# A change to a kernel

A Trainium2 kernel in raw Bass. Each change is traced through the code before it is run; then its result is given, and at the end why.

## The inputs

From the reference program:

~~~python
D_MODEL = 1024
BATCH = 1
SEQ = 256
DEPTH = 1
D_MIX = D_MODEL
D_POOL = D_MIX // 2
D_ATTN = D_MIX - D_POOL
POOL_WINDOWS = (2, 4, 8, 16)
N_POOL_GROUPS = len(POOL_WINDOWS)
POOL_GROUP_DIM = D_POOL // N_POOL_GROUPS
HEAD_DIM = 64
N_HEADS = D_ATTN // HEAD_DIM
DILATION_PAIRS = ((128, 1), (512, 4), (2048, 16))
Q_BLOCK = 128
D_PROJ_IN = D_POOL + 3 * D_ATTN
D_FF = 2816
N_MOD = 9
EPS = 1e-6
DEPTH_2 = 2
N_MIXERS = 2
N_HEADS_2 = D_MODEL // HEAD_DIM
MIX_WIDTH = N_HEADS_2 * HEAD_DIM
N_KV_A = max(1, N_HEADS_2 // 8)
N_KV_B = max(1, N_HEADS_2 // 4)
WINDOW = 128
MOBA_BLOCK = 256
MOBA_TOPK = 3
MOBA_Q_CHUNK = 16
ROPE_THETA = 10000.0
NORM_EPS = 1e-5
NEG = -1e30
N_LAYERS_A = (DEPTH_2 + 1) // 2
N_LAYERS_B = DEPTH_2 // 2
IN_A = 2 * MIX_WIDTH + 2 * N_KV_A * HEAD_DIM
IN_B = 2 * MIX_WIDTH + 2 * N_KV_B * HEAD_DIM
_drawn_inputs = setup_inputs
def setup_inputs(seed=0):
    out = dict(first_inputs(seed))
    for name, value in second_inputs(seed + 1).items():
        if name != "x":
            out[name + "_2"] = value
    return out
def setup_inputs(seed=0):
    import zlib
    import numpy as np
    out = dict(_drawn_inputs(seed))
    spreads = {}
    factors = {'b_ada': 2.69,
     'g_ffn1': 7.367,
     'g_mix': 4.872,
     'pool_scale': 5.284,
     'g_ffn2': 7.279,
     'norm_g_2': 8.0,
     'sinks_a_2': 5.317,
     'final_g_2': 2.943}
    for name, (base, spread) in spreads.items():
        noise = np.random.default_rng([zlib.crc32(name.encode()), seed]).standard_normal(out[name].shape)
        drawn = base * np.exp(spread * noise) if base else spread * noise
        out[name] = jnp.asarray(drawn.astype(out[name].dtype))
    for name, factor in factors.items():
        out[name] = (out[name] * factor).astype(out[name].dtype)
    return out
~~~

## The kernel

This version passes the check below. Parts that the changes do not touch are left out, as marked.

~~~python
from contextlib import ExitStack
import numpy as np
import concourse.bass as bass
from concourse import mybir
F32 = mybir.dt.float32
F32R = mybir.dt.float32r
ALU = mybir.AluOpType
ACT = mybir.ActivationFunctionType
AX_X = mybir.AxisListType.X
P = 128
S = 256
D = 1024
DC = D // P
F = 2816
UC = 256
# ... lines 16 to 22 left out
MOD_UNITS = 9 * D // UC
MOD_START = 2 * D // UC
SW = 384
C_IDENT, C_ROT, C_DIST, C_MULT, C_WIN, C_CAUSAL = 0, 128, 256, 640, 1024, 1408
C_COS, C_SIN, C_COUNT, C_END = 1792, 2048, 2304, 2368
# ... lines 28 to 51 left out
MIX_NORM = {"pool": 1, "window": 4, "causal": 5}
STAT = {4: 3, 5: 4}
def mixer_plan():
    u, p, r, h, g, y, z = 3 * FB, 0, 0, 0, 0, 0, 0
    mods = 20
    plans = {}
    for name in ("pool", "window", "causal"):
# ... lines 59 to 67 stand in the diff
            for i in range(1, 4):
                order += [f"Q{i}", f"TPV{i - 1}", "ROTQ", f"Z{i}", f"SC{i}"]
            order += ["OUTA", "OUTC", "TPV3", "OUTB", "OUT1", "OUT2", "OUT3"]
        for what in order:
# ... lines 72 to 109 left out
        for st, after in zip(steps, steps[1:]):
# ... lines 111 to 118 left out
ADA_SLOT = {a: 1 if 9 <= a < 19 else a % 2 for a in range(MOD_START, MOD_UNITS)}
ADA_SLOT.update({a: (0, 2, 1)[(a - 19) % 3] for a in BY_ROWS})
def macc_slot(a):
    return a - 10 if 10 <= a < 19 else a - 34 if a >= 34 else None
def ada_landings(a):
# ... lines 124 to 129 stand in the diff
FFN_UNIT = (0, 3 * FB + 12)
FFN_NORM = (0, 2)
RESIDUAL = {1: 0, 2: 1, 3: 2, 5: 3}
def build(nc, x, c, w_ada, b_ada, g_ffn1, w1_gate, w1_up, w1_down, g_mix, w_in, w_pool, pool_scale, w_out,
          g_ffn2, w2_gate, w2_up, w2_down, g_final, norm_g_2, w_in_a_2, sinks_a_2, w_in_b_2, w_out_2,
          final_g_2, shape_consts, out):
    with ExitStack() as ctx:
        def sb(name, shape, dt=F32):
            return ctx.enter_context(nc.sbuf_tensor(name, shape, dt))
        def sem(name):
            return ctx.enter_context(nc.semaphore(name))
# ... lines 141 to 143 left out
        ada = sb("ada", [P, 2, DC, UC])
        macc = sb("macc", [P, 2, UC])
# ... lines 146 to 154 left out
        xo = sb("xo", [P, 2, D])
# ... lines 156 to 171 left out
        biasT = sb("biasT", [P, 72])
        gainT = sb("gainT", [P, 60])
        cpad = sb("cpad", [P, DC, 32])
        mod = sb("mod", [P, 72])
        coefA = sb("coefA", [P, 3, DC])
        gate_h = sb("gate_h", [P, 2, DC])
        sinks = sb("sinks", [P, 16])
        fgain = sb("fgain", [P, D])
        tiny = sb("tiny", [P, 4])
# ... lines 181 to 186 stand in the diff
        esink = sb("esink", [P, 4, 2])
        rden = sb("rden", [P, 4, 2])
        fss = sb("fss", [P, 2, 4])
        fst = sb("fst", [P, 3, 2])
        acc = [ctx.enter_context(nc.psum_tensor(f"acc{i}", [P, 512], F32)) for i in range(4)]
        sc = [ctx.enter_context(nc.psum_tensor(f"sc{i}", [P, 512], F32)) for i in range(2)]
        tp0 = ctx.enter_context(nc.psum_tensor("tp0", [P, 512], F32))
        stat = ctx.enter_context(nc.psum_tensor("stat", [P, 512], F32))
        tp = [tp0, acc[2]]
        rot_ps = sc[0]
# ... lines 197 to 205 stand in the diff
        rcol_ps = stat[:, S + 8:S + 10]
        plain_sq = [tmp[:, m, 0:S] for m in range(4)] + [pw[:, m, 0:S] for m in range(2)] + [og[:, m] for m in range(2)]
        sz_flat, q_flat = sz[:, :, :].rearrange("p b n -> p (b n)"), qraw[:, :, :].rearrange("p b n -> p (b n)")
# ... lines 209 to 222 left out
        hidden = tmp[:, 2:4, 0:S]
        hid_hi = [hhi, yhi[:, 0:2]]
# ... lines 225 to 230 stand in the diff
        lo_done = sem("lo_done")
        ffn_used = sem("ffn_used")
# ... lines 233 to 239 left out
        row_done = sem("row_done")
        ada_in = [sem(f"ada_in{s}") for s in range(3)]
        set_done = sem("set_done")
# ... lines 243 to 247 left out
        macc_done = sem("macc_done")
        halved = sem("halved")
        mod_cols = sem("mod_cols")
        mod_done = sem("mod_done")
# ... lines 252 to 312 left out
        w_ada_v = by_chunk(w_ada[0])
# ... lines 314 to 331 left out
        def _(sp):
            def load_unit(u, view, add=0, reps=None):
                if u >= NS or reps is not None:
                    sp.wait_ge(lo_done, u - NS + 1 + (3 * reps if reps is not None else 0))
                sp.dma_start(raw[:, u % NS, :].rearrange("p (c n) -> p c n", c=view.shape[1]),
                             view).then_inc(landed[u % NS], 16)
            def load_ada(a, reps=None):
                col = a * UC if reps is None else reps * UC + a * UC
                last = slot_before(a)
# ... lines 341 to 349 stand in the diff
            sp.dma_start(rowsB[52:60, :], c.rearrange("a (k p) -> (a k) p", p=P)).then_inc(rows_in, 16)
            sp.dma_start(rowsB[0:8, :], g_ffn1.rearrange("a (k p) -> (a k) p", p=P)).then_inc(rows_in, 16)
            sp.dma_start(rowsA, b_ada.rearrange("a (k p) -> (a k) p", p=P)).then_inc(rows_in, 16)
            for n, a in enumerate(START_ORDER):
                if n == 7:
                    load_unit(0, ffn_w[0][0][:, :, 0:UC])
                if n >= 4:
                    sp.wait_ge(row_done, n - 3)
                sp.dma_start(start_slots[n % 4], w_ada_v[:, :, a * UC:(a + 1) * UC]).then_inc(ada0_in[n % 4], 16)
            sp.wait_ge(row_done, 5)
            load_unit(1, ffn_w[0][1][:, :, 0:UC])
            for f in range(2):
                base = FFN_UNIT[f]
                gate, up, down = ffn_w[f]
                if f == 1:
# ... lines 365 to 367 left out
                    sp.wait_ge(sm_read, 4)
                    sp.dma_start(fgain[:, :], final_g_2.rearrange("(a n) -> a n", a=1).to_broadcast([P, D])
                                 ).then_inc(late_in, 16)
                    sp.dma_start(sinks[:, :], sinks_a_2.to_broadcast([P, 16])).then_inc(late_in, 16)
# ... lines 372 to 374 left out
                if first:
                    sp.wait_ge(row_done, 6)
                    load_unit(2, gate[:, :, UC:2 * UC])
                    load_unit(3, up[:, :, UC:2 * UC])
                    sp.wait_ge(row_done, MOD_START)
# ... lines 380 to 382 left out
                for start, end in ((1, 4), (4, FB - 1)) if first else ((0, 4), (4, FB - 1)):
# ... lines 384 to 390 left out
                    if end == 4 and first:
                        sp.dma_start(consts[:, P:C_END], shape_consts[:, P:C_END]).then_inc(tables_in, 16)
# ... lines 393 to 398 left out
                if first:
                    sp.dma_start(wpool[:, :, :], w_pool[0].rearrange("g c d -> c g d")).then_inc(wpool_in, 16)
# ... lines 401 to 415 left out
            for j in range(4):
                if j < 3:
                    sp.wait_ge(res_out, j + 1)
                else:
                    sp.wait_ge(last_out, 1)
                sp.dma_start(out[0].rearrange("(b p) n -> p b n", p=P)[:, :, j * UC:(j + 1) * UC],
                             xo[:, :, j * UC:(j + 1) * UC]).then_inc(out_sent, 16)
            sp.wait_ge(out_sent, 64)
        @block.gpsimd
        def _(pool):
            steps = [0]
            def link(ins):
                steps[0] += 1
                ins.then_inc(pool_step, 1)
                pool.wait_ge(pool_step, steps[0])
            def product(a, reps=None):
                to = ada[:, ADA_SLOT[a]]
                pool.wait_ge(ada_in[ADA_SLOT[a]], ada_landings(a) + (16 * reps if reps is not None else 0))
                nc.gpsimd.tensor_tensor(to, to, c_mul, ALU.mult).then_inc(prod_done, 1)
            def add_squares(k):
                for m in range(1, 4):
                    pool.wait_ge(sq_done, DC * k + m + 1)
                    if m > 1:
                        pool.wait_ge(sqs_done, 3 * (k - 1) + m - 1)
                    first = sq[:, 0] if m == 1 else std[:, :]
                    nc.gpsimd.tensor_tensor(std[:, :], first, sq[:, m], ALU.add).then_inc(sqs_done, 1)
            nc.gpsimd.memset(ones[:, :], 1.0).then_inc(set_done, 1)
            nc.gpsimd.memset(pw[:, :, :], 0.0).then_inc(set_done, 1)
            nc.gpsimd.memset(cpad[:, :, :], 0.0).then_inc(set_done, 1)
            pool.wait_ge(c_done, 1)
            product(8)
# ... lines 447 to 449 left out
            def bias(h):
                slope = 2.0 ** (-8.0 * (h + 1) / 8)
                link(nc.gpsimd.tensor_scalar(alibi_at[h], consts[:, C_DIST:C_DIST + SW], -slope, None, ALU.mult))
                nc.gpsimd.tensor_tensor(alibi_at[h], alibi_at[h], consts[:, C_MULT:C_MULT + SW],
                                        ALU.add).then_inc(alibi_done, 1)
            def pooling(g):
                src = tmp[:, g]
                own = tmp[:, g, 8:8 + S]
                for i in range(g + 1):
                    to = pw[:, i % 2]
# ... lines 460 to 496 left out
        def _(act):
            def high(u, reps=None, by=None):
# ... lines 499 to 501 left out
                act.wait_ge(landed[u % NS], n + 16 * reps if reps is not None else n)
                nc.scalar.activation(whi[:, u % NS], raw[:, u % NS], ACT.Copy).then_inc(hi_done, 1)
# ... lines 504 to 520 left out
            def input_high(k, chunks=range(DC)):
                for m in chunks:
                    act.wait_ge(res_done, DC * (3 if k == 4 else 5) + m + 1)
                    nc.scalar.activation(nhi[:, m], hT[:, m], ACT.Copy, scale=input_gain(k, m)).then_inc(nhi_done, 1)
# ... lines 525 to 536 left out
            def job(st):
# ... lines 538 to 546 left out
                elif kind == "K":
                    to = kd[:, 2 * i:2 * i + 2] if mixer == "pool" else kraw[:, :, :]
# ... lines 549 to 556 left out
                elif kind == "KV":
                    nc.scalar.activation(kraw[:, 0], bank[:, 0:S], ACT.Copy).then_inc(k_out, 1)
# ... lines 559 to 580 left out
                if kind == "W":
                    act.wait_ge(job_out, st["p"] + 1)
                    nc.scalar.activation(yhi[:, 2 * i:2 * i + 2], kraw[:, :, :], ACT.Copy).then_inc(yhi_done, 1)
# ... lines 584 to 588 left out
            def duplicate(st):
                act.wait_ge(rope_done, st["r"] + 1)
                for half in range(2):
                    for src in range(2):
                        if st["mixer"] == "window":
                            to, of = kd[64 * half:64 * half + 64, src], kraw[64 * src:64 * src + 64, 0]
                        else:
                            to, of = kd[64 * half:64 * half + 64, src::2], kraw[64 * src:64 * src + 64, :]
# ... lines 597 to 614 left out
            def probabilities(st, n):
                h = st["h"] + n
                act.wait_ge(tp_done, h + 1)
                nc.scalar.activation(probT[:, h % 2], tp[h % 2][:, 0:SW], ACT.Copy).then_inc(pt_done, 1)
            def outputs(st):
                probabilities(st, 2)
                probabilities(st, 3)
                for n in range(2):
                    g = st["g"] + n
                    act.wait_ge(og_done, g + 1)
                    nc.scalar.activation(yhi[:, y_chunk(st, n)], og[:, g % 2], ACT.Copy).then_inc(yhi_done, 1)
# ... lines 626 to 695 left out
            def ffn(f):
                base, n0 = FFN_UNIT[f], FB * f
                done = (FB * 3 - 1) * f
                def silu(i, reps=None):
                    add = reps if reps is not None else 0
                    if n0 + i > 0:
                        act.wait_ge(hid_done, n0 + i + add)
                    nc.scalar.activation(silu_g, sc[0][:, :].rearrange("p (b n) -> p b n", b=2),
                                         ACT.Silu).then_inc(silu_done, 1)
                def hidden_high(i, reps=None, buf=0):
                    act.wait_ge(hid_done, n0 + i + 1 + (reps if reps is not None else 0))
                    nc.scalar.activation(hid_hi[buf][:, :, :], hidden, ACT.Copy).then_inc(hhi_done, 1)
# ... lines 708 to 739 left out
            for at, g in ((8, g_mix), (16, g_ffn2), (32, norm_g_2), (48, pool_scale)):
                rows = g.rearrange("a (k p) -> (a k) p", p=P)
                act.dma_start(rowsB[at:at + rows.shape[0], :], rows).then_inc(rows_in, 16)
            act.dma_start(rowsB[24:32, :], g_final.rearrange("(k p) -> k p", p=P)).then_inc(rows_in, 16)
            act.wait_ge(gains_done, 2)
            act.wait_ge(set_done, 4)
            nc.scalar.activation(cpad[:, :, 0], gainT[:, 52:60], ACT.Silu).then_inc(c_done, 1)
            load_sqrt(0)
            squares(0)
            deviation(0)
            act.wait_ge(cols_done, 1)
# ... lines 751 to 761 left out
            load_exp()
            high(FFN_UNIT[0] + 3 * FB + 2)
# ... lines 764 to 771 stand in the diff
            high(FFN_UNIT[1] + 3 * FB + 2)
            act.wait_ge(late_in, 32)
# ... lines 774 to 780 left out
            for b in range(2):
                to = xo[:, b, 3 * UC:4 * UC]
                ins = nc.scalar.activation(to, to, ACT.Copy, scale=fst[:, 2, b:b + 1])
            ins.then_inc(last_out, 1)
        @block.vector
        def _(dve):
            steps = [0]
            def link(ins):
                steps[0] += 1
                ins.then_inc(dve_step, 1)
                dve.wait_ge(dve_step, steps[0])
            def low(u, reps=None):
                if u >= UNITS:
                    return
                dve.wait_ge(hi_done, u + 1 + (3 * reps if reps is not None else 0))
                nc.vector.tensor_tensor(wlo[:, u % NS], raw[:, u % NS], whi[:, u % NS].bitcast(F32),
                                        ALU.subtract).then_inc(lo_done, 1)
            def residual(k, chunks=range(DC)):
                for m in chunks:
# ... lines 800 to 802 left out
                    if k == 5:
                        ins = nc.vector.tensor_tensor(hT[:, m], upd, hT[:, m], ALU.add)
                    else:
                        gate = mod[:, 40 + m:41 + m] if k == 2 else gate_h[:, k // 2, m:m + 1]
                        ins = nc.vector.scalar_tensor_tensor(out=hT[:, m], in0=upd, scalar=gate, in1=hT[:, m],
                                                             op0=ALU.mult, op1=ALU.add)
                    ins.then_inc(res_done, 1)
            def inverse_deviation(k):
                dve.wait_ge(std_done, k + 1)
                link(nc.vector.reciprocal(rstd[:, :], std[:, :]))
            def normalise(k):
                inverse_deviation(k)
                if k == 1:
                    mod_out(12, mod2_ps, 8)
# ... lines 817 to 823 stand in the diff
                    if m < DC:
                        if m >= 4:
# ... lines 826 to 828 left out
                    if m > 0:
                        n = m - 1
                        dve.wait_ge(nhi_done, DC * tnum[k] + n + 1)
                        nc.vector.scalar_tensor_tensor(out=nlo[:, n], in0=tn[:, n % 4], scalar=norm_shift(k, n),
                                                       in1=nhi[:, n].bitcast(F32), op0=ALU.add,
# ... lines 834 to 839 left out
            def token_scales(k):
# ... lines 841 to 844 left out
                link(nc.vector.tensor_tensor(sin_r, consts[:, C_SIN:C_SIN + S], rstd[:, :], ALU.mult))
# ... lines 846 to 848 left out
            def plain_inverse():
                dve.wait_ge(plain_std, 1)
                link(nc.vector.reciprocal(rstd3, std[:, :]))
# ... lines 852 to 855 left out
            def reduce_products(a, reps=None):
                add = reps if reps is not None else 0
# ... lines 858 to 864 stand in the diff
                part = ada[:, ADA_SLOT[a]]
                n = 2 * (a - 8 if a < 19 else a - 21)
                nc.vector.tensor_tensor(part[:, 0:4], part[:, 0:4], part[:, 4:8], ALU.add).then_inc(halved, 1)
                dve.wait_ge(halved, n + 1 + 2 * add)
                nc.vector.tensor_tensor(part[:, 0:2], part[:, 0:2], part[:, 2:4], ALU.add).then_inc(halved, 1)
# ... lines 870 to 876 stand in the diff
            def coefficient(k, lo=0, up=8):
                return nc.vector.scalar_tensor_tensor(
                    out=coefA[:, k, lo:up], in0=mod[:, 24 * k + 8 + lo:24 * k + 8 + up], scalar=1.0,
                    in1=gainT[:, gain_col[k] + lo:gain_col[k] + up], op0=ALU.add, op1=ALU.mult)
            def copy_row(n):
                dve.wait_ge(row_done, n + 1)
                if n >= 2:
                    dve.wait_ge(mod_cols, n - 1)
# ... lines 885 to 892 stand in the diff
                nc.vector.tensor_tensor(mod[:, 0:16].rearrange("p (k n) -> p k n", k=2)[:, :, both],
                                        pair_ps[i][:, 0:4].rearrange("p (k n) -> p k n", k=2),
                                        biasT[:, 0:16].rearrange("p (k n) -> p k n", k=2)[:, :, both],
                                        ALU.add).then_inc(mod_done, 2)
                dve.wait_ge(mod_done, 2 * i + 2)
                link(coefficient(0, 2 * i, 2 * i + 2))
# ... lines 899 to 919 left out
            def rope(st):
# ... lines 921 to 927 left out
                if one:
                    src, ps = kraw[:, 0], rot_ps[:, 0:S]
                    a, b, to, co, si = rope_c[:, 0], rope_s[:, 0], kraw[:, 0], cos_r, sin_r
                else:
                    src = kraw[:, :, :] if st["kind"] == "ROTK" else qraw[:, :, :]
                    ps = rot_ps[:, :].rearrange("p (b n) -> p b n", b=2)
                    a, b, co, si = rope_c, rope_s, cos2, sin2
                    to = kraw[:, :, :] if st["kind"] == "ROTK" else qT[:, :, :]
# ... lines 936 to 939 left out
                nc.vector.tensor_tensor(to, a, b, ALU.add).then_inc(rope_done, 1)
# ... lines 941 to 984 left out
            def final_gain(j):
                dve.wait_ge(fss_done, j + 1)
                for b in range(2):
                    cols = slice(j * UC, (j + 1) * UC)
                    ins = nc.vector.tensor_tensor(xo[:, b, cols], out_acc["last"][j][:, b * S:(b + 1) * S], fgain[:, cols],
                                                  ALU.mult)
                ins.then_inc(gained, 1)
            def mixer(name):
                before, query = None, None
                for st in PLANS[name]:
# ... lines 995 to 1040 left out
                    elif kind == "TPV":
# ... lines 1042 to 1044 left out
                        if name == "pool" and before["kind"] == "OUTC":
                            low(query["u"] + NS)
                    elif kind in ("OUTB", "OUT"):
# ... lines 1048 to 1052 left out
                        if name == "causal" or st["i"] < 2 or st["i"] == 2 and name == "pool":
                            low(st["u"] + NS)
                        elif name == "window" and st["i"] == 3:
# ... lines 1056 to 1065 stand in the diff
                pair = acc[st["p"] % 2][:, :].rearrange("p (b n) -> p b n", b=2)
                nc.vector.tensor_tensor(pair, pair, rstd2, ALU.mult).then_inc(zr_done, 1)
            def gate(st):
                dve.wait_ge(job_out, st["p"] + 1)
                pair = acc[st["p"] % 2][:, :].rearrange("p (b n) -> p b n", b=2)
                nc.vector.scalar_tensor_tensor(out=sz[:, :, :], in0=sz[:, :, :], scalar=1.0, in1=pair, op0=ALU.add,
                                               op1=ALU.mult).then_inc(z_done, 1)
            def ffn(f):
                base, n0 = FFN_UNIT[f], FB * f
                done = (FB * 3 - 1) * f
                up_ps = sc[1][:, :].rearrange("p (b n) -> p b n", b=2)
                def hidden_product(i, reps=None):
                    add = reps if reps is not None else 0
                    dve.wait_ge(silu_done, n0 + i + 1 + add)
                    if n0 + i > 0:
                        dve.wait_ge(hlo_done, n0 + i + add)
                    nc.vector.tensor_tensor(hidden, silu_g, up_ps, ALU.mult).then_inc(hid_done, 1)
                def hidden_low(i, reps=None, buf=0):
                    dve.wait_ge(hhi_done, n0 + i + 1 + (reps if reps is not None else 0))
# ... lines 1085 to 1120 left out
                if f == 1:
                    mod_out(32, mod1_ps, 4)
                    dve.wait_ge(mod_done, MOD_UNITS)
                    link(nc.vector.tensor_scalar(gate_h[:, 1], mod[:, 64:72], 0.5, None, ALU.mult))
                else:
                    mod_out(8, mod1_ps, 4)
                    dve.wait_ge(mod_done, 12)
                    link(nc.vector.tensor_scalar(gate_h[:, 0], mod[:, 16:24], 0.5, None, ALU.mult))
                if f == 0:
                    residual(1)
                else:
                    for m in range(DC):
                        residual(3, (m,))
                        if m:
                            input_low(4, m - 1)
                    input_low(4, DC - 1)
# ... lines 1137 to 1142 stand in the diff
            nc.vector.memset(tiny[:, 3:4], EPS1 * EPS2).then_inc(set_done, 1)
            dve.wait_ge(rows_t, 2)
            nc.vector.tensor_copy(biasT[:, :], sc[0][:, 0:72]).then_inc(gains_done, 1)
            nc.vector.tensor_copy(gainT[:, :], sc[0][:, 128:188]).then_inc(gains_done, 1)
            dve.wait_ge(c_done, 1)
            for m in range(DC):
                dve.wait_ge(x_t, 2 * (m // 2) + 2)
                nc.vector.tensor_copy(hT[:, m], acc[m // 2][:, (m % 2) * S:(m % 2 + 1) * S]).then_inc(res_done, 1)
# ... lines 1151 to 1161 left out
                pair_out(i)
                normalise_pair(i)
            low(1)
# ... lines 1165 to 1172 stand in the diff
            normalise(2)
            low(FFN_UNIT[1] + 2)
            ffn(1)
            low(FFN_UNIT[1] + 3 * FB + 2)
            dve.wait_ge(late_in, 32)
            link(nc.vector.tensor_scalar(sinks_neg[:, :], sinks[:, :], -1.0, None, ALU.mult))
# ... lines 1179 to 1183 left out
            nc.vector.tensor_reduce(fst[:, 0], fss[:, :, :], AX_X, ALU.add).then_inc(fsum_done, 1)
# ... lines 1185 to 1189 left out
            for j in range(3):
                for b in range(2):
                    to = xo[:, b, j * UC:(j + 1) * UC]
# ... lines 1193 to 1195 left out
        def _(pe):
            mm = nc.tensor.matmul
# ... lines 1198 to 1201 left out
            def sum_squares(k, m, first, last=False):
# ... lines 1203 to 1206 left out
                src = std[:, :] if m is None else sq[:, m % 4]
                mm(ss_ps, ones[:, :], src, start=first, stop=last).then_inc(ss_done, 1)
# ... lines 1209 to 1212 left out
                    sum_squares(k, 4, False)
                    sum_squares(k, 5, False)
            def sums_after(k):
# ... lines 1216 to 1222 stand in the diff
                    ins = mm(to[:, n:n + 1], sums[:, n * P:(n + 1) * P], ones[:, 0:1], start=True, stop=True)
                ins.then_inc(mod_cols, 1)
            def ada_rows(n):
                pe.wait_ge(ada0_in[n % 4], 16 * (n // 4 + 1))
                if n >= 2:
                    pe.wait_ge(macc_done, n - 1)
                for ch in range(DC):
                    part = slice(32 * (ch % 4), 32 * (ch % 4) + 32)
                    ins = mm(row_ps[n % 2][part, 0:UC], cpad[:, ch, :], start_slots[n % 4][:, ch, :], start=ch < 4,
                             stop=ch >= 4, skip_group_check=True)
                ins.then_inc(row_done, 1)
            def late_rows(a):
                pe.wait_ge(ada_in[ADA_SLOT[a]], ada_landings(a))
                pe.wait_ge(macc_done, a - 1)
                for ch in range(DC):
                    part = slice(32 * (ch % 4), 32 * (ch % 4) + 32)
# ... lines 1239 to 1244 stand in the diff
                    for m in range(2):
                        ins = mm(pair_ps[i][:, at + m:at + m + 1], macc[:, n % 2, m * P:(m + 1) * P], ones[:, 0:1],
                                 start=True, stop=True)
                    ins.then_inc(mod_cols, 1)
            def project(bank, slot, k=None, chunks=(0, 1), over=range(DC)):
                hi, lo = rows8(whi, slot), rows8(wlo, slot)
                order = [(m, ch) for m in chunks for ch in range(DC)]
                if k is not None:
                    order = [(m, ch) for ch in over for m in chunks]
                for m, ch in order:
                    if k is not None and m == 0:
# ... lines 1256 to 1260 left out
            def project_rows(bank, slot, col, width, at0):
                hi, lo = rows8(whi, slot), rows8(wlo, slot)
                for b in range(2):
                    for ch in range(DC):
                        tok = slice(b * P, (b + 1) * P)
                        to = bank[:, at0 + b * width:at0 + (b + 1) * width]
# ... lines 1267 to 1269 left out
                        ins = mm(to, nlo[:, ch, tok], hi[:, ch, w], start=False, stop=(ch == DC - 1),
                                 skip_group_check=True)
                return ins
            def job(st):
# ... lines 1274 to 1298 left out
                if kind == "V":
                    if st["rcol"]:
                        token_columns(MIX_NORM[st["mixer"]])
                    ins = project_rows(bank, u % NS, 0, UC, 0)
# ... lines 1303 to 1307 left out
                    token_columns(MIX_NORM[st["mixer"]])
                    ins = project(bank, u % NS, chunks=(1,))
# ... lines 1310 to 1317 stand in the diff
                elif kind == "Z":
                    if st["mixer"] == "window" and st["i"] == 0:
                        pe.wait_ge(plain_sums, 1)
                        pe.wait_ge(rcol_done, 1)
                        mm(ss_ps, ones[:, :], plain_sq[0], start=True, stop=True).then_inc(plain_mm, 1)
# ... lines 1323 to 1336 left out
            def rotate(st):
# ... lines 1338 to 1345 left out
                if st["kind"] == "ROTK" and st["mixer"] == "window":
                    mm(rot_ps[:, 0:S], rotation, kraw[:, 0], start=True, stop=True).then_inc(rot_done, 1)
# ... lines 1348 to 1351 left out
            def scores(st, heads):
                if st["mixer"] == "pool":
                    pe.wait_ge(job_out, st["q"] + 1)
                    pe.wait_ge(mod_done, st["mods"])
# ... lines 1356 to 1375 left out
            def values(st, pair):
# ... lines 1377 to 1382 left out
                to = o_ps[pair]
                cols = [head_place(st["mixer"], st["local"] + 2 * pair + n)[2] for n in range(2)]
# ... lines 1385 to 1425 left out
            def out_product(st, j, m, chunks, first, last):
                hi, lo = rows8(whi, st["u"] % NS), rows8(wlo, st["u"] % NS)
                at = slice(m * P, (m + 1) * P)
                for ch in chunks:
                    if j == 0 and m == 0:
                        y_ready(st, ch)
                    to = out_acc[RESIDUAL[MIX_NORM[st["mixer"]] + 1]][j]
# ... lines 1433 to 1435 left out
            def out_rows(st, j, b, chunks, last):
                hi, lo = rows8(whi, st["u"] % NS), rows8(wlo, st["u"] % NS)
                tok = slice(b * P, (b + 1) * P)
                to = out_acc["last"][j][:, b * S:(b + 1) * S]
                for ch in chunks:
# ... lines 1441 to 1444 left out
                    ins = mm(to, ylo[:, ch, tok], hi[:, ch], start=False, stop=last and ch == chunks[-1],
                             skip_group_check=True)
# ... lines 1447 to 1453 left out
            def out_step(st, before, part):
# ... lines 1455 to 1458 left out
                if kind in ("OUTA", "OUT"):
                    pe.wait_ge(lo_done, st["u"] + 1)
                    pe.wait_ge(job_out, st["jobs"] - (kind == "OUTA"))
# ... lines 1462 to 1502 left out
            def mixer(name):
                before, part = None, None
                for st in PLANS[name]:
# ... lines 1506 to 1510 left out
                    elif kind == "TPV" and before["kind"] == "OUTC":
# ... lines 1512 to 1515 left out
                    elif kind == "SC":
                        if st["next"]["kind"] == "OUTA" and name == "pool":
# ... lines 1518 to 1520 left out
                    elif kind == "TPV":
                        attend(st, before["kind"] == "Q")
# ... lines 1523 to 1539 stand in the diff
                def gate(u, i, reps=None, norm=None):
                    add = reps if reps is not None else 0
                    pe.wait_ge(lo_done, u + 1 + 3 * add)
                    if n0 + i > 0:
                        pe.wait_ge(silu_done, n0 + i + add)
                    project(sc[0], u % NS, norm).then_inc(ffn_used, 1)
                def up(u, i, reps=None):
                    add = reps if reps is not None else 0
                    pe.wait_ge(lo_done, u + 1 + 3 * add)
                    if n0 + i > 0:
                        pe.wait_ge(hid_done, n0 + i + add)
                    project(sc[1], u % NS).then_inc(ffn_used, 1)
                def down(u, i, reps=None, buf=0):
                    add = reps if reps is not None else 0
                    hi, lo = rows2(whi, u % NS), rows2(wlo, u % NS)
                    first = reps is None and i == 0
                    pe.wait_ge(lo_done, u + 1 + 3 * add)
                    pe.wait_ge(hlo_done, n0 + i + 1 + add)
# ... lines 1558 to 1580 left out
                for m, ins in down(base + 32, FB - 1, buf=1):
                    ins.then_inc(delta, 1)
                    if f == 0 and m in (1, 3, 5):
                        n = m // 2
                        mod_sum(12 + n, mod2_ps[:, 2 * n:2 * n + 2])
                if f == 0:
                    pe.wait_ge(mod_done, 12)
                    sum_squares(1, None, True)
                    late_rows(19)
                    sum_squares(1, 4, False)
                    sum_squares(1, 5, False)
                    sums_after(1)
                    for n in range(3, 7):
# ... lines 1594 to 1601 stand in the diff
            nc.tensor.transpose(sc[0][:, 128:188], rowsB, ident[0:60, 0:60]).then_inc(rows_t, 1)
            pe.wait_ge(x_in, 16)
            for m in range(DC):
                for b in range(2):
                    at = (m % 2) * S + b * P
                    ins = nc.tensor.transpose(acc[m // 2][:, at:at + P], xo[:, b, m * P:(m + 1) * P], ident)
                ins.then_inc(x_t, 1)
            pe.wait_ge(set_done, 4)
            pe.wait_ge(c_done, 1)
            pe.wait_ge(res_done, 4)
            ada_rows(0)
            for m in range(DC):
                sum_squares(0, m, m == 0, m == DC - 1)
            for i in range(4):
# ... lines 1616 to 1632 left out
        for st in PLANS[name]:
# ... lines 1634 to 1641 left out
def kernel(**inputs):
# ... lines 1643 to 1646 left out
    for name in _INS:
        a = np.ascontiguousarray(inputs[name])
        arrays[f"in_{name}_dram"] = a
        args.append(nc.dram_tensor(f"in_{name}_dram", a.shape, mybir.dt.from_np(a.dtype), kind="ExternalInput").ap())
    arrays["shape_consts_dram"] = shape_constants()
    args.append(nc.dram_tensor("shape_consts_dram", (P, C_END), F32, kind="ExternalInput").ap())
# ... lines 1653 to 1656 left out
~~~

## The check

Each version is built for the chip and then run in the instruction-level simulator with its race detector on. The run must end, and the outputs must be finite and agree with the reference within bounds. A version can fail by a data race, a semaphore race, a deadlock, NaN or inf, wrong values, a read of memory that it has not written, or a refusal by the build. The simulator fills memory that was never written with NaN and refuses most reads of bytes that still belong to an earlier tile. The race detector takes semaphore waits and drains, with what follows from them, as order. Queue order serves between TensorE's matmuls and transposes, except in the row-tile case below; on another engine it does not order a compute instruction's write after an earlier compute instruction's read, whatever the distance. It also counts as data races, when nothing orders them, two engines on one PSUM bank and 32-partition quadrant, reads included; two matmuls from different row tiles of one tiling mode into one bank and quadrant; and two Pool instructions in which different Q7 cores both read or both write the same 16 partitions, the cores being counted from each operand's start partition. A wait on an engine's compute instruction covers its earlier compute instructions. Most reads of SBUF or PSUM bytes last written under another tensor's name are refused, padding included.

## Change 1, to the kernel above

~~~diff
--- before.py
+++ after.py
@@ -59,9 +59,9 @@
         steps = []
         first_job, first_head, first_pair, first_y, first_rot = p, h, g, y, r
         if name == "pool":
-            order = ["U0", "MOD20", "ROW22", "U1", "ROW23", "K0", "MOD22", "ROW24", "K1", "ROW25", "V0", "MOD24",
-                     "ROW26", "Q0", "ROW27", "W0", "W1", "V1", "SC0", "Q1", "TPV0", "SC1", "OUTA", "OUTC",
-                     "TPV1", "OUTB", "MOD26", "ROW28", "OUT1", "ROW29", "OUT2", "MOD28", "ROW30", "OUT3", "MOD30"]
+            order = ["U0", "ROW22", "U1", "ROW23", "K0", "MOD20", "ROW24", "K1", "ROW25", "V0", "ROW26", "Q0",
+                     "ROW27", "W0", "W1", "MOD24", "V1", "SC0", "Q1", "TPV0", "SC1", "OUTA", "OUTC", "TPV1", "OUTB",
+                     "ROW28", "OUT1", "ROW29", "OUT2", "ROW30", "OUT3", "MOD28"]
         else:
             order = ["KV0", "ROTK", "Q0"] if name == "window" else ["K0", "Q0", "ROTK", "V0"]
             order += ["ROTQ", "Z0", "SC0"]
@@ -124,6 +124,11 @@
     return 16 * sum(ADA_SLOT[n] == ADA_SLOT[a] for n in range(MOD_START, a + 1))
 def products(a):
     return sum(n not in BY_ROWS for n in range(MOD_START, a + 1))
+FIRST_QUAD = 20
+def quad(a):
+    return (a - FIRST_QUAD) // 4
+def sums_upto(a):
+    return a if a <= FIRST_QUAD else a - 9
 def slot_before(a):
     return max([n for n in range(MOD_START, a) if ADA_SLOT[n] == ADA_SLOT[a]], default=-1)
 START_ORDER = (4, 0, 5, 1, 6, 2, 7, 3)
@@ -181,6 +186,7 @@
         junk = sb("junk", [P, 8])
         norm_cols = sb("norm_cols", [P, 3, DC])
         rcol = sb("rcol", [P, 2])
+        select = sb("select", [P, 4])
         sinks_neg = sb("sinks_neg", [P, 16])
         nm = sb("nm", [P, 4, 2])
         den = sb("den", [P, 4, 2])
@@ -197,9 +203,10 @@
         out_acc = {1: [acc[0], acc[1]] * 2, 3: [acc[1], acc[0]] * 2, "last": [acc[1], acc[0], acc[2], acc[3]]}
         o_ps = [acc[3], stat]
         ss_ps = stat[:, 0:S]
-        mod1_ps, mod2_ps, mod3_ps = stat[:, S:S + 8], sc[0][:, 0:16], acc[3][:, 0:4]
+        mod1_ps, mod2_ps, mod3_ps = stat[:, S:S + 8], sc[0][:, 0:16], acc[3][:, 0:8]
         row_ps = acc[0:2]
         late_row_ps = [acc[2], tp0]
+        quad_ps = [acc[2], tp0, acc[2]]
         pair_ps = [tp0, acc[2], acc[3], sc[1]]
         rope_c, rope_s = tn[:, 0:2], tn[:, 2:4]
         cos_r, sin_r, rstd3 = sq[:, 0], sq[:, 1], sq[:, 2]
@@ -225,6 +232,8 @@
         hid_lo = [hlo, ylo[:, 0:2]]
         start_slots = [raw[:, n, :].rearrange("p (c n) -> p c n", c=DC) for n in (1, 2)] + [ada[:, 0], ada[:, 1]]
         ada_at = [ada[:, 0], ada[:, 1], xo[:, :, :].rearrange("p b n -> p (b n)").rearrange("p (c n) -> p c n", c=DC)]
+        quad_at = [t.rearrange("p c n -> p (c n)").rearrange("p (c n) -> p c n", c=2) for t in (ada[:, 0], ada[:, 1])]
+        quad_at.append(xo[:, :, :])
         c_mul = cpad[:, :, 0:1].to_broadcast([P, DC, UC])
         landed = [sem(f"landed{s}") for s in range(NS)]
         hi_done = sem("hi_done")
@@ -341,9 +350,15 @@
                 if last in BY_ROWS:
                     sp.wait_ge(row_done, MOD_START + last - 19 + 1)
                 elif last >= 0:
-                    sp.wait_ge(macc_done, last + 1 + (reps if reps is not None else 0))
+                    sp.wait_ge(macc_done, sums_upto(last + 1) + (reps if reps is not None else 0))
                 elif ADA_SLOT[a] == 2:
                     sp.wait_ge(x_t, DC)
+                if FIRST_QUAD <= a < 32:
+                    q, k = quad(a), a % 4
+                    col = (FIRST_QUAD + 4 * q) * UC
+                    sp.dma_start(quad_at[ADA_SLOT[a]], w_ada_v[:, 2 * k:2 * k + 2, col:col + 4 * UC]
+                                 ).then_inc(ada_in[ADA_SLOT[a]], 16)
+                    return
                 sp.dma_start(ada_at[ADA_SLOT[a]], w_ada_v[:, :, bass.ds(col, UC)]).then_inc(ada_in[ADA_SLOT[a]], 16)
             sp.dma_start(xo[:, :, :], x[0].rearrange("(b p) n -> p b n", p=P)).then_inc(x_in, 16)
             sp.dma_start(consts[:, 0:P], shape_consts[:, 0:P]).then_inc(consts_in, 16)
@@ -764,8 +779,8 @@
             mixer("pool")
             deviation(2)
             act.wait_ge(row_done, MOD_START + 31 - 19 + 1)
-            act.wait_ge(mod_cols, 30)
-            nc.scalar.activation(macc[:, 1], late_row_ps[1][:, 0:UC], ACT.Copy).then_inc(macc_done, 1)
+            act.wait_ge(mod_cols, FIRST_QUAD + 1)
+            nc.scalar.activation(macc[:, 0], quad_ps[2][:, 0:UC], ACT.Copy).then_inc(macc_done, 1)
             norm_high(2)
             high(FFN_UNIT[1] + 2)
             ffn(1)
@@ -817,7 +832,7 @@
                     dve.wait_ge(mod_done, 20)
                     link(coefficient(1))
                 elif k == 2:
-                    mod_out(30, mod2_ps)
+                    quad_out(2, mod2_ps)
                     dve.wait_ge(mod_done, 32)
                     link(coefficient(2))
                 for m in range(DC + 1):
@@ -858,7 +873,7 @@
                 dve.wait_ge(prod_done, products(a) + add)
                 slot = macc_slot(a)
                 if slot is None:
-                    dve.wait_ge(mod_cols, a - 1)
+                    dve.wait_ge(mod_cols, a - 1 if a < 19 else 23)
                     to = macc[:, a % 2]
                 else:
                     to = sums_at[:, slot * UC:(slot + 1) * UC] if reps is None else sums_at[:, bass.ds(reps * UC + slot * UC, UC)]
@@ -870,7 +885,7 @@
                 dve.wait_ge(halved, n + 2 + 2 * add)
                 nc.vector.tensor_tensor(to, part[:, 0], part[:, 1], ALU.add).then_inc(macc_done, 1)
             def mod_out(a, ps, count=2):
-                dve.wait_ge(mod_cols, a + count)
+                dve.wait_ge(mod_cols, sums_upto(a + count))
                 cols = slice(2 * a, 2 * (a + count))
                 nc.vector.tensor_tensor(mod[:, cols], ps[:, 0:2 * count], biasT[:, cols],
                                         ALU.add).then_inc(mod_done, count)
@@ -885,8 +900,18 @@
                 nc.vector.tensor_copy(macc[:, n % 2], row_ps[n % 2][:, 0:UC]).then_inc(macc_done, 1)
             def copy_late_row(a):
                 dve.wait_ge(row_done, MOD_START + a - 19 + 1)
-                dve.wait_ge(mod_cols, a - 9 if a < 21 else a - 1)
+                dve.wait_ge(mod_cols, a - 9)
                 nc.vector.tensor_copy(macc[:, a % 2], late_row_ps[a % 2][:, 0:UC]).then_inc(macc_done, 1)
+            def copy_quad(q):
+                dve.wait_ge(row_done, MOD_START + 4 * q + 5)
+                dve.wait_ge(mod_cols, FIRST_QUAD)
+                nc.vector.tensor_copy(macc[:, q % 2], quad_ps[q][:, 0:UC]).then_inc(macc_done, 1)
+            def quad_out(q, ps):
+                dve.wait_ge(mod_cols, FIRST_QUAD + q + 1)
+                cols = slice(40 + 8 * q, 48 + 8 * q)
+                nc.vector.tensor_tensor(mod[:, cols].rearrange("p (g b) -> p g b", b=2),
+                                        ps[:, 0:8].rearrange("p (b g) -> p g b", b=2),
+                                        biasT[:, cols].rearrange("p (g b) -> p g b", b=2), ALU.add).then_inc(mod_done, 4)
             def pair_out(i):
                 dve.wait_ge(mod_cols, 2 * i + 2)
                 both = slice(2 * i, 2 * i + 2)
@@ -1056,10 +1081,10 @@
                             low(st["u"] - 1 + NS)
                         if name == "causal" and st["i"] < 3:
                             final_gain(st["i"])
-                    elif kind == "ROW":
-                        copy_late_row(st["i"])
-                    elif kind == "MOD" and st["i"] < 30:
-                        mod_out(st["i"], mod3_ps)
+                    elif kind == "ROW" and st["i"] % 4 == 3:
+                        copy_quad(quad(st["i"]))
+                    elif kind == "MOD" and st["i"] < 28:
+                        quad_out(quad(st["i"]), mod3_ps)
                     before = st
             def scale_z(st):
                 dve.wait_ge(job_done, st["p"] + 1)
@@ -1137,6 +1162,9 @@
                     low(u + 5)
                 if f == 0:
                     copy_late_row(19)
+            link(nc.vector.memset(select[:, :], 0.0))
+            for g in range(4):
+                link(nc.vector.memset(select[32 * g:32 * g + 32, g:g + 1], 1.0))
             nc.vector.memset(tiny[:, 0:1], EPS1)
             nc.vector.memset(tiny[:, 1:2], EPS2)
             nc.vector.memset(tiny[:, 2:3], 0.0)
@@ -1165,8 +1193,6 @@
             low(2)
             ffn(0)
             normalise(1)
-            copy_late_row(20)
-            copy_late_row(21)
             low(FFN_UNIT[0] + 3 * FB + 2)
             dve.wait_ge(tables_in, 16)
             mixer("pool")
@@ -1216,7 +1242,7 @@
                 sum_squares(k, 6, False)
                 sum_squares(k, 7, False, True)
             def mod_sum(a, to):
-                pe.wait_ge(macc_done, a + 1)
+                pe.wait_ge(macc_done, sums_upto(a + 1))
                 slot = macc_slot(a)
                 sums = macc[:, a % 2] if slot is None else vp[:, slot]
                 for n in range(2):
@@ -1239,6 +1265,21 @@
                     ins = mm(late_row_ps[a % 2][part, 0:UC], cpad[:, ch, :], ada_at[ADA_SLOT[a]][:, ch, :], start=ch < 4,
                              stop=ch >= 4, skip_group_check=True)
                 ins.then_inc(row_done, 1)
+            def quad_rows(a):
+                q, k = quad(a), a % 4
+                pe.wait_ge(ada_in[ADA_SLOT[a]], ada_landings(a))
+                pe.wait_ge(macc_done, FIRST_QUAD + q)
+                for n in range(2):
+                    for g in range(4):
+                        ins = mm(quad_ps[q][32 * g:32 * g + 32, 0:UC], cpad[:, 2 * k + n, :],
+                                 quad_at[ADA_SLOT[a]][:, n, g * UC:(g + 1) * UC], start=k == 0 and n == 0,
+                                 stop=k == 3 and n == 1, skip_group_check=True)
+                ins.then_inc(row_done, 1)
+            def quad_sums(q, to):
+                pe.wait_ge(macc_done, FIRST_QUAD + q + 1)
+                for b in range(2):
+                    ins = mm(to[:, 4 * b:4 * b + 4], macc[:, q % 2, b * P:(b + 1) * P], select[:, :], start=True, stop=True)
+                ins.then_inc(mod_cols, 1)
             def pair_sums(i):
                 for at, n in ((2, 2 * i), (0, 2 * i + 1)):
                     pe.wait_ge(macc_done, n + 1)
@@ -1310,8 +1351,8 @@
                 elif kind == "Q" and st["next"]["kind"] == "TPV":
                     project(bank, u % NS, chunks=(0,))
                     if st["mixer"] == "pool":
-                        pe.wait_ge(macc_done, 28)
-                        pe.wait_ge(mod_done, 26)
+                        pe.wait_ge(macc_done, FIRST_QUAD + 2)
+                        pe.wait_ge(mod_done, 28)
                     transposes(st["next"], 0)
                     transposes(st["next"], 1)
                     ins = project(bank, u % NS, chunks=(1,))
@@ -1523,17 +1564,16 @@
                     elif kind in ("OUTA", "OUTB", "OUT"):
                         out_step(st, before, part)
                     elif kind == "ROW":
-                        late_rows(st["i"])
+                        quad_rows(st["i"])
                     elif kind == "MOD":
                         ps = mod3_ps
-                        if st["i"] == 30:
+                        if st["i"] == 28:
                             sums_after(2)
-                            late_rows(31)
+                            quad_rows(31)
                             pe.wait_ge(sm_read, st["h"])
                             ps = mod2_ps
                         pe.wait_ge(mod_done, st["i"])
-                        mod_sum(st["i"], ps[:, 0:2])
-                        mod_sum(st["i"] + 1, ps[:, 2:4])
+                        quad_sums(quad(st["i"]), ps)
                     before = st
             def ffn(f):
                 base, n0, k = FFN_UNIT[f], FB * f, FFN_NORM[f]
@@ -1594,8 +1634,8 @@
                         mod_sum(12 + n, mod2_ps[:, 2 * n:2 * n + 2])
                     mod_sum(19, mod2_ps[:, 14:16])
                     pe.wait_ge(res_done, DC * 1 + 6)
-                    late_rows(20)
-                    late_rows(21)
+                    quad_rows(20)
+                    quad_rows(21)
             pe.wait_ge(consts_in, 16)
             pe.wait_ge(rows_in, 128)
             nc.tensor.transpose(sc[0][:, 0:72], rowsA, ident[0:72, 0:72]).then_inc(rows_t, 1)
~~~

### Trace

1. Hunks in order.
- Plan: pool order keeps ROW22 to ROW30; MODs become MOD20 (after K0), MOD24 (after W1) and MOD28 (last).
- Helpers `quad`, `sums_upto`.
- New SBUF tile `select` [128,4].
- PSUM: `mod3_ps` widened to 8 columns of acc[3]; `quad_ps` = acc[2], tp0, acc[2].
- `quad_at`: slots viewed as [P,2,1024].
- SP: slot wait via `sums_upto`; units 20 to 31 load two chunks by 1024 columns.
- ACT: copies `quad_ps[2]` into macc[0].
- DVE: `quad_out`, `copy_quad`, new `mod_cols` values, `select` memsets, two late copies removed.
- PE: `quad_rows`, `quad_sums`, changed Q1, MOD and FFN-end waits.

2. Does the algebra keep the values? Unit a=20 has q=0, k=0 and loads chunks 0,1 of columns 5120..6143; a=23 loads chunks 6,7. Slice g of 256 columns is unit 20+4q+g. The matmul takes `cpad[:, 2 * k + n, :]`, 128 by 32, into partitions 32g..32g+31. Over four calls each quadrant gets all eight chunks. `select` has a 1 in column g on exactly that quadrant, so `to[:, 4*b+g]` is half b of unit g. `quad_out` writes column 40+8q+2g+b, which is 2a+b. For q=1, g=3, b=1 that is 55 = 2·27+1. The values agree.

3. Accumulation. `start=k == 0 and n == 0` fires once per quadrant. The Trainium skill's PSUM page says `first_mm` clears the bank only over the quadrants written, so four groups in one bank at different quadrants do not disturb each other. All use K=128, hence one row tile. Could another matmul enter the bank while a group is open? q=0 holds acc[2] from the end of `ffn(0)` to ROW23, q=1 holds tp0 from ROW24 to ROW27, and q=2 holds acc[2] from ROW28 to unit 31. The pool output uses acc[0], acc[1]; visible job banks are acc[p%2]; tp0/acc[2] transposes come in Q1/TPV, between q=1 and q=2. No printed write enters an open group.

4. Entry of acc[2] for q=0: `pe.wait_ge(res_done, DC * 1 + 6)` follows the residual reads of chunks 4 and 5, held by acc[2], assuming the two-per-bank layout of the printed x transposes. `pe.wait_ge(macc_done, 20)` is already met, because `mod_sum(19)` waited for 20.

5. `row_done`: 8 start rows, then 19 makes 9, 20 to 23 make 10 to 13, 27 makes 17, 31 makes 21. `copy_quad(0)` waits 8+0+5=13, `copy_quad(1)` 17, ACT 21. Each covers the whole quad.

6. `macc_done`: units 0 to 19 give 20; copies give 21, 22 and, by ACT, 23. `quad_rows(24)` waits 21, `quad_rows(28)` waits 22. ACT's increment follows `row_done` 21, itself after PE saw 22, so DVE's and ACT's increments cannot change places. Unit 32: `sums_upto(33)` = 24 = 23+1. SP with last=33 waits 25, the second after 23. The counts hold.

7. `mod_cols`: 20 from units 0 to 19, then 21, 22, 23. `quad_out(q)` waits 21+q. `mod_out(32, mod1_ps, 4)` waits 27 = 23+4. `mod_out(12, ..., 8)` waits 20. Unit 19's wait stays at 10.

8. macc reuse. q=0 writes macc[0] and q=1 macc[1] after `mod_cols` 20, past unit 19's reader. ACT overwrites macc[0] after 21, past `quad_sums(0)`. Unit 32 overwrites macc[0] and unit 33 macc[1] after 23, past `quad_sums(2)`. `macc_slot` puts 34 and 35 elsewhere. Each writer has its reader closed by a semaphore.

9. acc[3] as `mod3_ps`: MOD20 waits `mod_done` 20, which DVE posts after residual(1) in `normalise(1)`. MOD24 waits 24, posted by `quad_out(0)` with its increment of 4. The later user is o_ps[0]; before TPV0's transposes, Q1 waits `pe.wait_ge(mod_done, 28)`. The same place waits `macc_done` 22, so tp0's copy has ended before transposes overwrite it. Unit 19's copy out of tp0 lies before `macc_done` 20.

10. Could `st["mods"]` go wrong? Its assignment is left out. A step of 2 per MOD would wait for 24 at SC0, and i+2 would wait for 26; `mod_done` reaches 28 from MOD24, which stands before SC0, so neither hangs. Would a wait of only 24 expose a bank? The visible score bank is `sc`, not acc[3], and the acc[3] user comes after Q1's 28. The omitted score lines cannot be checked further.

11. Deadlock in pool. PE at MOD20 needs `copy_quad(0)`, which DVE does at ROW23, needing PE's ROW23, earlier on PE. DVE at MOD20 needs only `quad_sums(0)`. At MOD24 PE needs DVE's ROW27, before W0. At the end PE issues `sums_after(2)` and `quad_rows(31)` before waiting for 23; ACT passes `deviation(2)`, sees row 21 and `mod_cols` 21, and copies. DVE then sees 23. No cycle appears.

12. Slot loads. Unit 22 (slot 0) waits row 19, 23 (slot 2) row 20, 24 (slot 1) row 21. Unit 20 in xo waits `x_t` 8; unit 21 waits `macc_done` 19. `row_done` still rises once per unit. Source and target shapes are both [128,2,1024], one completion of 16, so `ada_landings` stays right.

13. Removed waits. `copy_late_row(20)`/`(21)` held DVE for rows 20, 21; `copy_quad(0)` at 13 covers them. Does `residual(2)` see mod[40:48] complete on DVE itself? PE's wait on 28 in Q1, then DVE's wait on PE's later results, orders it. Columns 48 to 63 are covered by `dve.wait_ge(mod_done, 32)`, reached by 28+4.

14. Exit of q=2: ACT's read of acc[2] ends before 23, which PE waits for in `quad_sums(2)` before `ffn(1)`. Entry at ROW28 follows OUTB, whose y comes after ACT's probability copies. mod2_ps in sc[0] is written after `sm_read`; `normalise(2)` reads it before producing the normalised input that the gate needs.

15. `select`: memset whole, then at partitions 0, 32, 64, 96, each linked by `dve_step`; PE reads it after `macc_done` 21 from DVE. Operands are fp32 in SBUF, output fp32 in PSUM; `quad_out` has one PSUM input. Legal, and written before its first read.

16. Weighing: no fault was followed to an end. The riskiest new access is the long-open accumulation in acc[2] and tp0 next to attention transposes; Q1's waits on 22 and 28 close it. What remains is unseen code, mainly `mods` and other constants on these counters. The forecast is that it passes.

Verdict before the run: it passes the check (chance of passing: 84 in 100).

### Result

The version passed the check. It also gave the right result on a Trainium2 chip.

## Why change 1 passed

A near version failed with a data race:

~~~text
RaceCondition: Serialization hazard (Pool instruction with Q7 core 0 writing SBUF partitions 32-47 then Pool instruction with Q7 core 2 writing SBUF partitions 32-47): the earlier instruction is Pool instruction #7 and engine Pool is only synchronized with Pool instructions through #5 when the current instruction issues; two Q7 cores both reading, or both writing, the same 16 SBUF partitions at the same time can corrupt data and hang the Pool engine (seen on trn2 hardware). Make the Pool engine wait for the earlier instruction's completion before it issues the current one.
Earlier instruction:
[cut]
~~~

From that version to this one:

~~~diff
--- before.py
+++ after.py
@@ -455,8 +455,4 @@
                     first = sq[:, 0] if m == 1 else std[:, :]
                     nc.gpsimd.tensor_tensor(std[:, :], first, sq[:, m], ALU.add).then_inc(sqs_done, 1)
-            link(nc.gpsimd.memset(select[:, :], 0.0))
-            for g in range(4):
-                ins = nc.gpsimd.memset(select[32 * g:32 * g + 32, g:g + 1], 1.0)
-            ins.then_inc(set_done, 1)
             nc.gpsimd.memset(ones[:, :], 1.0).then_inc(set_done, 1)
             nc.gpsimd.memset(pw[:, :, :], 0.0).then_inc(set_done, 1)
@@ -762,5 +758,5 @@
             act.dma_start(rowsB[24:32, :], g_final.rearrange("(k p) -> k p", p=P)).then_inc(rows_in, 16)
             act.wait_ge(gains_done, 2)
-            act.wait_ge(set_done, 5)
+            act.wait_ge(set_done, 4)
             nc.scalar.activation(cpad[:, :, 0], gainT[:, 52:60], ACT.Silu).then_inc(c_done, 1)
             load_sqrt(0)
@@ -1167,4 +1163,7 @@
                 if f == 0:
                     copy_late_row(19)
+            link(nc.vector.memset(select[:, :], 0.0))
+            for g in range(4):
+                link(nc.vector.memset(select[32 * g:32 * g + 32, g:g + 1], 1.0))
             nc.vector.memset(tiny[:, 0:1], EPS1)
             nc.vector.memset(tiny[:, 1:2], EPS2)
@@ -1648,5 +1647,5 @@
                     ins = nc.tensor.transpose(acc[m // 2][:, at:at + P], xo[:, b, m * P:(m + 1) * P], ident)
                 ins.then_inc(x_t, 1)
-            pe.wait_ge(set_done, 5)
+            pe.wait_ge(set_done, 4)
             pe.wait_ge(c_done, 1)
             pe.wait_ge(res_done, 4)
~~~

The new operand `select` could most easily have broken. It needs a full clear, then four partial writes starting at partitions 0, 32, 64 and 96. Here they run on the Vector engine, each ordered by `link(nc.vector.memset(select[32 * g:32 * g + 32, g:g + 1], 1.0))`, and PE reads `select` only after `pe.wait_ge(macc_done, FIRST_QUAD + q + 1)`, at least 21, met by the Vector copy that follows those memsets.

The near version issued them on Pool, with a wait only after the full clear. The check and the message together fix the rule: Q7 cores are counted from an operand's start partition, and two different cores writing the same 16 partitions need a completion wait or an explicit drain between them, whatever tile they write. The memset at start 32 has core 0 writing partitions 32-47. A memset from partition 0 has core 2 there, likely `nc.gpsimd.memset(ones[:, :], 1.0)`, the next Pool instruction after the loop. Synchronisation through #5 fits the linked clear; #7 then fits g=1. The Trainium skill says consecutive Pool instructions are no barrier between Q7 cores.

Moving the writes also removes one `set_done` increment, so the waits drop from 5 to 4: `ones`, `pw`, `cpad` and the last `tiny` memset.

The trace in hindsight. The forecast was right. Step 15 holds the decisive place: "each linked by `dve_step`", with the read placed after `macc_done` 21. It did not set out why four partial fills from shifted partitions would be dangerous on Pool. Recounted, the row counts 13, 17 and 21, the macc counts 21 to 25, the `mod_cols` counts 21, 22, 23 and 27, and the column map 40+8q+2g+b all hold. 

Step 4 rests on an assumed bank layout for the residual; steps 10, 13 and 14 rest partly on left-out lines (`mods`, the residual body, the y waits). The pass settles these for this program under the checker: no hang and no race there. The separate chip result was right too.

To carry over. When a change fills a tile piecewise from shifted start partitions, check which engine does it: on Pool, recount the Q7 cores from each operand's start and look for a completion wait or an explicit drain before neighbouring Pool instructions, even those on other tiles.
